# A change to a kernel

A Trainium2 kernel in raw Bass. Each change is traced through the code before it is run; then its result is given, and at the end why.

## The inputs

From the reference program:

~~~python
D_MODEL = 2048
BATCH = 1
SEQ = 128
DEPTH = 2
DEC_BATCH = 1
DEC_SEQ = 128
PAST_LEN = 128
GRID_W = 64
N_MIXERS = 2
N_HEADS = 16
HEAD_DIM = D_MODEL // N_HEADS
NA_ROWS_MAX = 8
NA_COLS = 16
RPB_R = 2 * NA_ROWS_MAX - 1
RPB_C = 2 * NA_COLS - 1
S5_CH = 16
S5_GROUPS = D_MODEL // S5_CH
S5_P = 64
Q_BLOCK = 128
EPS = 1e-6
DT_MIN = 0.001
DT_MAX = 0.1
kernel_name = "hybrid_na_s5_prefix_denoise_step"
_drawn_inputs = setup_inputs
def setup_inputs(seed: int = 0) -> dict:
    key = jax.random.key(seed)
    ks = jax.random.split(key, 32)
    f32 = jnp.float32
    d = D_MODEL
    sd = d ** -0.5
    def nrm(k, shape, s=1.0):
        return jax.random.normal(k, shape, f32) * s
    n_idx = jnp.arange(S5_P, dtype=f32)
    return {
        "x_prompt": nrm(ks[0], (BATCH, SEQ, d)),
        "x_sample": nrm(ks[1], (DEC_BATCH, DEC_SEQ, d)),
        "cache_l0_k": nrm(ks[2], (DEC_BATCH, PAST_LEN, N_HEADS, HEAD_DIM)),
        "cache_l0_v": nrm(ks[3], (DEC_BATCH, PAST_LEN, N_HEADS, HEAD_DIM)),
        "state_l1_s5": nrm(ks[4], (DEC_BATCH, 2, 2, S5_GROUPS, S5_P), 0.5),
        "c": nrm(ks[5], (DEC_BATCH, d)),
        "c_ctx": nrm(ks[6], (d,)),
        "l0_norm_g": 1.0 + nrm(ks[7], (d,), 0.1),
        "l0_w_ada": nrm(ks[8], (d, 3 * d), 0.5 * sd),
        "l0_b_ada": nrm(ks[9], (3 * d,), 0.01),
        "l0_w_in": nrm(ks[10], (d, 4 * d), sd),
        "l0_rpb": nrm(ks[11], (N_HEADS, RPB_R, RPB_C), 0.1),
        "l0_w_out": nrm(ks[12], (d, d), sd),
        "l1_norm_g": 1.0 + nrm(ks[13], (d,), 0.1),
        "l1_w_ada": nrm(ks[14], (d, 3 * d), 0.5 * sd),
        "l1_b_ada": nrm(ks[15], (3 * d,), 0.01),
        "l1_w_in": nrm(ks[16], (d, 2 * d), sd),
        "l1_a_re": -0.5 + nrm(ks[17], (2, S5_GROUPS, S5_P), 0.01),
        "l1_a_im": jnp.pi * n_idx + nrm(ks[18], (2, S5_GROUPS, S5_P), 0.01),
        "l1_log_dt": jax.random.uniform(ks[19], (2, S5_GROUPS), f32,
                                        minval=math.log(DT_MIN), maxval=math.log(DT_MAX)),
        "l1_b_re": nrm(ks[20], (2, S5_GROUPS, S5_P, S5_CH), (2.0 * S5_CH) ** -0.5),
        "l1_b_im": nrm(ks[21], (2, S5_GROUPS, S5_P, S5_CH), (2.0 * S5_CH) ** -0.5),
        "l1_c_re": nrm(ks[22], (2, S5_GROUPS, S5_CH, S5_P), (2.0 * S5_P) ** -0.5),
        "l1_c_im": nrm(ks[23], (2, S5_GROUPS, S5_CH, S5_P), (2.0 * S5_P) ** -0.5),
        "l1_d": nrm(ks[24], (d,)),
        "l1_w_glu": nrm(ks[25], (d, d), sd),
        "l1_b_glu": nrm(ks[26], (d,), 0.01),
        "l1_w_out": nrm(ks[27], (d, d), sd),
        "final_norm_g": 1.0 + nrm(ks[28], (d,), 0.1),
    }
def setup_inputs(seed=0):
    import zlib
    import numpy as np
    out = dict(_drawn_inputs(seed))
    spreads = {}
    factors = {'cache_l0_k': 2.937,
     'l0_b_ada': 4.257,
     'l0_rpb': 64.0,
     'l1_b_ada': 3.047,
     'l1_a_re': 20.615,
     'l1_b_glu': 64.0,
     'l1_c_re': 3.219,
     'l1_c_im': 3.234}
    for name, (base, spread) in spreads.items():
        noise = np.random.default_rng([zlib.crc32(name.encode()), seed]).standard_normal(out[name].shape)
        drawn = base * np.exp(spread * noise) if base else spread * noise
        out[name] = __import__('jax').numpy.asarray(drawn.astype(out[name].dtype))
    for name, factor in factors.items():
        out[name] = (out[name] * factor).astype(out[name].dtype)
    return out
~~~

## The kernel

This version passes the check below. Parts that the changes do not touch are left out, as marked.

~~~python
import math
from contextlib import ExitStack
import concourse.bass as bass
from concourse import mybir
import numpy as np
F32 = mybir.dt.float32
F32R = mybir.dt.float32r
ALU = mybir.AluOpType
ACT = mybir.ActivationFunctionType
AX = mybir.AxisListType.X
P = 128
D = 2048
KT = D // P
NS = 2
BN = 512
CK = 4
NCK = KT // CK
NH = 16
HB = BN // P
EPS = 1e-6
QSCALE = float(P) ** -0.5
GRID_W, NA_COLS, NA_ROWS = 64, 16, 8
NEG = -1e30
S5G, S5P, S5C = 128, 64, 16
CH = 4
NCH = P // CH
M2 = NS * NCH
NW = 4
NR = 16
GW = 2 * NR
NDL = 2 * CH - 1
B_IN0, B_OUT0, B_IN1, B_GLU, B_OUT1, B_END = 0, 16, 20, 28, 32, 36
A_EARLY = 8
UB = 2 * NCK
NU = B_END * UB
AHEAD = 3
TG = KT // 2
STAGES = (B_IN0, B_OUT0, B_IN1, B_GLU, B_OUT1)
EARLY = (("ada", 0), ("ada", 1), ("ada", 2), ("ada", 3), ("b", 0), ("ada", 4), ("band", 0), ("ada", 5), ("b", 1), ("band", 1), ("ada", 6), ("b", 2), ("band", 2), ("ada", 7), ("b", 3), ("band", 3))
ROUND = 1.5 * 2.0 ** 23
TWO_PI_HI = 6.28125
TWO_PI_LO = 2 * math.pi - TWO_PI_HI
def ada_beside(b):
    if 0 <= b < 12:
        return 8 + b
    if B_OUT0 <= b < B_OUT0 + 4:
        return 20 + b - B_OUT0
    return None
S5_BESIDE = (("u", 0, UB * 22 + 1, 2), ("S", 0, UB * 22 + 3, 9), ("u", 1, UB * 23 + 4, 2), ("S", 1, UB * 23 + 6, 9),
             ("u", 2, UB * 25 + 2, 2))
SCAN_FROM = (UB * 23 + 4, UB * 24 + 7)
SCAN_LAG = 20
def s5_beside(k):
    return next(((step, w, k - first) for step, w, first, n in S5_BESIDE if first <= k < first + n), (None, 0, 0))
def is_gate(a):
    return a % 12 >= 8
def fins(b):
    return sum(1 + is_gate(ada_beside(x)) for x in range(b) if ada_beside(x) is not None)
def fin_bank(b):
    return 4 if b == B_IN1 else 7
def ada_order(b):
    return sum(ada_beside(x) is not None for x in range(b))
def build(nc, d):
    with ExitStack() as ctx:
        K = 1024
        def at(name, shape, off, dt=F32):
            return nc.alloc_sbuf_tensor_at(name, shape, dt, offset=16512 + off)
        def sem(name):
            return ctx.enter_context(nc.semaphore(name))
        raw = at("raw", [P, 4, CK * BN], 0)
        whi = at("whi", [P, 4, 2, BN], 32 * K, F32R)
        wlo = at("wlo", [P, 4, 2, BN], 48 * K, F32R)
        araw = at("araw", [P, 2, CK * BN], 64 * K)
        xhi = at("xhi", [P, KT, NS, P], 80 * K, F32R)
        xlo = at("xlo", [P, KT, NS, P], 96 * K, F32R)
        X = at("X", [P, NS, D], 112 * K)
        gate = at("gate", [P, NS, D], 128 * K)
        WA = at("WA", [P, NS, D], 144 * K)
        m = 160 * K
        ident = at("ident", [P, P], m)
        perm = at("perm", [P, P], m + 512)
# ... lines 82 to 85 left out
        gT = at("gT", [P, 2, KT], m + 6 * K + 512)
        shT = at("shT", [P, 2, KT, NS], m + 6 * K + 768)
        gsT = at("gsT", [P, 2, KT, NS], m + 7 * K + 256)
        condT = at("condT", [P, KT, NS], m + 7 * K + 512)
        stat = at("stat", [P, 32], m + 7 * K + 640)
# ... lines 91 to 119 left out
        py = at("py", [P, 2, CH, S5G], ar + 24 * K)
# ... lines 121 to 143 left out
        Y = at("Y", [P, NS, D], 112 * K)
# ... lines 145 to 147 left out
        ps = ctx.enter_context(nc.psum_tensor("ps", [P, 8, BN], F32))
        band_d = nc.dram_tensor("band_scratch", (NW, 4, 4, 2, S5C, NDL * S5C), F32).ap()
        bt_d = nc.dram_tensor("btab_scratch", (NW, P, NR * 2 * P), F32).ap()
        ct_d = nc.dram_tensor("ctab_scratch", (NW, P, 2, CH, GW, S5C), F32).ap()
        u_d = nc.dram_tensor("u_scratch", (NS * P, D), F32).ap()
        x_keep = nc.dram_tensor("x_keep", (P, NS * D), F32).ap()
        gate_keep = nc.dram_tensor("gate_keep", (P, NS * D), F32).ap()
        y_d = nc.dram_tensor("y_scratch", (NS * P, D), F32).ap()
        s_const, s_pole, s_par, s_x = sem("const_in"), sem("poles_in"), sem("params_in"), sem("x_in")
        s_raw = [sem(f"raw_in{i}") for i in range(4)]
        s_araw = [sem(f"araw_in{i}") for i in range(2)]
        s_hi, s_lo, s_wused = sem("w_hi"), sem("w_lo"), sem("w_used")
        s_ada0, s_ada1 = sem("ada_early_used"), sem("ada_used")
        s_cz, s_cond, s_adasb = sem("cond_zero"), sem("cond_ready"), sem("ada_sb")
        s_adaE, s_adaEout = sem("ada_early_fin"), sem("ada_early_out")
        s_adafin, s_adaout, s_bg = sem("ada_fin"), sem("ada_out"), sem("bgate_in")
        s_evA, s_evV = sem("acc_evacuated_act"), sem("acc_evacuated_dve")
        s_tp, s_taff, s_xhi, s_xlo = sem("t_pe"), sem("t_affine"), sem("x_hi"), sem("x_lo")
        s_dve, s_act, s_pool = sem("dve_order"), sem("act_order"), sem("pool_order")
        s_ang, s_exp, s_pow, s_pbpy = sem("s5_angles"), sem("s5_exp"), sem("s5_powers"), sem("pb_py")
        s_btm, s_btT, s_bs, s_bsout = sem("b_table"), sem("b_tr"), sem("b_staged"), sem("b_stored")
        s_ctm, s_ends, s_bbm = sem("c_table"), sem("c_ends"), sem("bb_ready")
        s_ctout = [sem(f"c_stored{i}") for i in range(2)]
        s_band, s_bandsb, s_bandd, s_bandout = sem("band_pe"), sem("band_sb"), sem("band_d"), sem("band_stored")
        s_attin, s_kvout = sem("att_in"), sem("kv_out")
        s_qT, s_qTsb, s_kT, s_kTsb = sem("qT_pe"), sem("qT_sb"), sem("kT_pe"), sem("kT_sb")
        s_sc, s_sub, s_prob, s_rs = sem("scores"), sem("scores_shifted"), sem("probs"), sem("row_sums")
        s_pT, s_pTsb, s_pv, s_og = sem("pT_pe"), sem("pT_sb"), sem("pv"), sem("gated_o")
        s_x2in, s_stat, s_rstd, s_xn = sem("x_again"), sem("square_sums"), sem("rstd"), sem("x_normed")
        s_ubout = [sem(f"u_stored{i}") for i in range(2)]
        s_u2, s_u2p, s_zero = sem("u2_in"), sem("u2_ordered"), sem("zeros")
        s_uT, s_uTsb = sem("uT_pe"), sem("uT_sb")
        s_bt = [sem(f"btab_in{i}") for i in range(2)]
        s_bth = [sem(f"b_half_in{i}") for i in range(2)]
        s_kept, s_back, s_kdz = sem("x_gate_kept"), sem("x_gate_back"), sem("kd_zero")
        s_hyf, s_factors = sem("hy_forward"), sem("scan_factors")
        s_ct, s_kd = [[sem(f"{x}{i}") for i in range(2)] for x in ("ctab_in", "kd_in")]
        s_h0 = sem("h0_in")
        s_S, s_Ssb, s_ST, s_STsb = sem("S_pe"), sem("S_sb"), sem("ST_pe"), sem("ST_sb")
        s_scan, s_hy, s_y, s_ysb = sem("scan"), sem("hy"), sem("y_pe"), sem("y_sb")
        s_yout, s_yin = [[sem(f"{x}{i}") for i in range(NW)] for x in ("y_stored", "y_in")]
        s_yz = sem("y_times_z")
        s_fs, s_fsT, s_fso = sem("fin_state"), sem("fin_T"), sem("fin_sb")
        s_mag = sem("s5_mag")
        s_vec, s_gsig, s_g = sem("vectors_in"), sem("glu_sig"), sem("gated_y")
        s_x2, s_fin, s_out, s_stout = sem("x2"), sem("final"), sem("y_out"), sem("state_out")
        block = ctx.enter_context(nc.Block())
        def utf(w):
            return (utf01, utf23)[w // 2][:, w % 2]
        def wait_evacuated(eng, b):
            if b < B_OUT0:
                eng.wait_ge(s_evA, NS * (b + 1))
            elif b < B_IN1:
                eng.wait_ge(s_evV, NS * (b - B_OUT0 + 1))
            elif b < B_GLU:
                eng.wait_ge(s_evA, NS * (B_OUT0 + b - B_IN1 + 1))
            else:
                eng.wait_ge(s_evV, NS * (B_IN1 - B_OUT0 + b - B_GLU + 1))
        def chain(eng, s):
            n = [0]
            def mark(ins):
                n[0] += 1
                ins.then_inc(s, 1)
                eng.wait_ge(s, n[0])
            return mark
        @block.sync
        def _(sp):
            for name, dst in (("condT", condT), ("ident", ident), ("perm", perm), ("selbc", selbc),
                              ("sel2", sel2), ("bT", bT), ("gT", gT)):
                sp.dma_start(dst[:], d[name]).then_inc(s_const, 16)
            for e in range(A_EARLY * NCK):
                if e >= 4:
                    sp.wait_ge(s_ada0, e - 3)
                sp.dma_start(raw[:, e % 4], d["wada"][e // NCK, :, e % NCK]).then_inc(s_raw[e % 4], 16)
            def half_b_table(n):
                if n == 0:
                    sp.wait_ge(s_bsout, 16 * NW)
                    for ri in range(2):
                        sp.wait_ge(s_ctout[ri], 16 * NW)
                    sp.wait_ge(s_bandout, 128 * NW)
                    sp.wait_ge(s_ada1, NCK * ada_order(B_END))
                if n >= 2:
                    sp.wait_ge(s_S, NR // 2 * (n - 1))
                half = NR // 2 * 2 * P
                sp.dma_start(bth[:, n % 2].rearrange("p r i c -> p (r i c)"),
                             bt_d[n // 2, :, n % 2 * half:(n % 2 + 1) * half]).then_inc(s_bth[n % 2], 16)
            def load_tables():
                def b_table(w):
                    sp.dma_start(btab[:, w % 2].rearrange("p r i c -> p (r i c)"), bt_d[w]).then_inc(s_bt[w % 2], 16)
                def y_tables(w):
                    sp.dma_start((ctab0, ctab1)[w % 2][:], ct_d[w]).then_inc(s_ct[w % 2], 16)
                    for e in range(2):
                        for s in range(CH):
                            p0 = e * CH * S5C + s * S5C
                            k0 = (CH - 1 - s) * S5C
                            sp.dma_start(kd[p0:p0 + S5C, w % 2, :, e * 64:e * 64 + 64],
                                         band_d[w, :, :, e].rearrange("q j c k -> c (q j) k")[:, :, k0:k0 + 64]).then_inc(s_kd[w % 2], 16)
# ... lines 245 to 284 left out
        def _(pool):
# ... lines 286 to 328 left out
            for hb in range(NH // HB):
                if hb >= 1:
                    pool.wait_ge(s_pv, hb)
                for name, dst in (("bias", bias_b), ("kcT", kc_b), ("vc", vc_b)):
                    pool.dma_start(dst[:], d[name][hb]).then_inc(s_attin, 16)
                if hb == 0:
                    pool.dma_start(bgate[:], d["bgate"][0].partition_broadcast(P)).then_inc(s_bg, 16)
                for i, name in ((1, "new_k"), (2, "new_v")):
                    pool.wait_ge(s_evA, NS * (4 * hb + i + 1))
                    pool.dma_start(d[name][:, hb * BN:(hb + 1) * BN], qkvz[:, i, 0]).then_inc(s_kvout, 16)
                    if hb == 0:
                        pool.wait_ge(s_adaout, 2 * i)
                        pool.dma_start(bgate[:], d["bgate"][i].partition_broadcast(P)).then_inc(s_bg, 16)
                if hb == 0:
                    pool.wait_ge(s_adaout, 6)
                    pool.dma_start(bgate[:], d["bgate"][3].partition_broadcast(P)).then_inc(s_bg, 16)
            pool.wait_ge(s_adaout, 8)
            pool.dma_start(bgate[:], d["bgate"][4].partition_broadcast(P)).then_inc(s_bg, 16)
            pool.wait_ge(s_og, 8)
            pool.wait_ge(s_kvout, 16 * 8)
            for st in range(NS):
                pool.dma_start(X[:, st], d["x"][st]).then_inc(s_x2in, 16)
            pool.dma_start(h0[:], d["h0"]).then_inc(s_h0, 16)
            for i in range(1, 4):
                pool.wait_ge(s_adaout, 16 + 2 * i)
                pool.dma_start(bgate[:], d["bgate"][4 + i].partition_broadcast(P)).then_inc(s_bg, 16)
            pool.wait_ge(s_x2, 4)
            pool.dma_start(x_keep, X[:].rearrange("p s c -> p (s c)")).then_inc(s_kept, 16)
            pool.wait_ge(s_adaout, fins(B_END))
            pool.dma_start(gate_keep, gate[:].rearrange("p s c -> p (s c)")).then_inc(s_kept, 16)
            seq(nc.gpsimd.memset(utf01[:], 0.0))
            nc.gpsimd.memset(utr[:], 0.0).then_inc(s_zero, 1)
            def store_u(w):
                wait_evacuated(pool, B_IN1 + w)
                for st in range(NS):
                    pool.dma_start(u_d[st * P:(st + 1) * P, w * BN:(w + 1) * BN], ub[:, w % 2, st]).then_inc(s_ubout[w % 2], 16)
                pool.wait_ge(s_ubout[w % 2], 32 * (w // 2 + 1))
# ... lines 366 to 403 left out
            pool.dma_start(gfin[:], d["g_fin"].partition_broadcast(P)).then_inc(s_vec, 16)
            pool.wait_ge(s_tp, 4 * TG)
            pool.wait_ge(s_yz, 1)
            pool.dma_start(X[:].rearrange("p s c -> p (s c)"), x_keep).then_inc(s_back, 16)
# ... lines 408 to 414 left out
        def _(pe):
            mm = nc.tensor.matmul
            tr = nc.tensor.transpose
            def ada_chunk(bank, rhs, c):
                for j in range(CK):
                    last = mm(ps[32 * j:32 * j + 32, bank], cT32[:, c * CK + j], rhs[:, j * BN:(j + 1) * BN],
                              start=c == 0, stop=c == NCK - 1)
                return last
            def ada_columns(a, out):
                for i in range(4):
                    last = mm(out[:, 2 * i:2 * i + 2], adasb[:, a % 2, i * P:(i + 1) * P], sel2[:],
                              start=True, stop=True)
                return last
            pe.wait_ge(s_const, 16 * 7)
            pe.wait_ge(s_cond, 1)
            def ada_early(a):
                if a >= 2:
                    pe.wait_ge(s_adasb, a - 1)
                for c in range(NCK):
                    pe.wait_ge(s_raw[c], 16 * (a + 1))
                    last = ada_chunk(4 if a % 2 == 0 else 1, raw[:, c], c)
                    last.then_inc(s_ada0, 1)
            def b_tables(w):
                pe.wait_ge(s_btm, 2 * (w + 1))
                for i in range(NR // 2):
                    n = w * 8 + i
                    if n >= 2:
                        pe.wait_ge(s_bs, n - 1)
                    for r in range(2):
                        for ri in range(2):
                            c0 = (2 * r + ri) * P
                            last = tr(ps[:, 5 + n % 2, c0:c0 + P],
                                      bt[:, ri, 2 * i + r].rearrange("p e c -> p (e c)"), ident[:])
                    last.then_inc(s_btT, 1)
# ... lines 449 to 478 left out
            pe.wait_ge(s_bs, 32)
            pe.wait_ge(s_adaEout, 1)
            def transposed(i, g):
                n = TG * i + g
# ... lines 483 to 487 left out
                if g >= AHEAD:
                    pe.wait_ge(s_xlo, n - AHEAD + 1)
                for k in range(2):
                    for st in range(NS):
# ... lines 492 to 494 left out
            def unit(b, u):
                k0 = UB * b + u
                if b in STAGES:
                    pe.wait_ge(s_xlo, TG * STAGES.index(b) + u + 1)
                if u == 0 and b >= 2:
                    wait_evacuated(pe, b - 2)
# ... lines 501 to 510 left out
            def q_or_k(src, dst_bank, s):
                for st in range(NS):
                    for h in range(HB):
                        last = tr(ps[:, dst_bank + st, h * P:(h + 1) * P], src[:, st, h * P:(h + 1) * P], ident[:])
                last.then_inc(s, 1)
            def attention(hb, b, u):
# ... lines 517 to 526 left out
                if (j, u) == (2, 7):
                    pe.wait_ge(s_kTsb, 2 * (hb + 1))
                    pe.wait_ge(s_attin, 48 * (hb + 1))
                    pe.wait_ge(s_adaout, fins(b))
                    for h in range(HB):
                        c = slice(h * P, (h + 1) * P)
# ... lines 533 to 536 left out
                if (j, u) == (3, 6):
                    pe.wait_ge(s_prob, 3 * (hb + 1))
                    pe.wait_ge(s_adaout, fins(b))
                    for i in range(3):
                        for h in range(HB):
# ... lines 542 to 553 left out
            def modulation(b, u):
                a0 = ada_beside(b - 1)
                a1 = ada_beside(b)
                if a0 is not None and u == 2:
                    pe.wait_ge(s_adasb, A_EARLY + ada_order(b))
                    if fins(b - 1) > 0:
                        pe.wait_ge(s_adaout, fins(b - 1))
                    if b % 4 == 3 and b < B_OUT0:
                        pe.wait_ge(s_sub, 3 * (b // 4 + 1))
                    elif 4 <= b < B_OUT0:
                        pe.wait_ge(s_pTsb, 3 * (b // 4))
                    if is_gate(a0):
# ... lines 566 to 568 left out
                    last.then_inc(s_adafin, 1)
                if a0 is not None and u == 4 and is_gate(a0):
                    pe.wait_ge(s_adaout, fins(b - 1) + 1)
                    mm(ps[:, fin_bank(b)], selbc[:, 1], adasb[:, a0 % 2], start=True, stop=True).then_inc(s_adafin, 1)
                if a1 is not None and u % 2 == 1:
                    c = u // 2
                    if c == 0:
# ... lines 576 to 595 left out
            def s5_sums(w, j):
                if j == 0:
                    pe.wait_ge(s_uTsb, 8 * (w + 1))
                    if w == 0:
                        pe.wait_ge(s_adaout, fins(B_END))
                    if w >= 2:
                        pe.wait_ge(s_bt[w % 2], 16)
                for r in (2 * j, 2 * j + 1) if j < NR // 2 else ():
                    n = NR // 2 * w + j
                    if n >= 2 and r % 2 == 0:
                        pe.wait_ge(s_Ssb, n - 1)
                    if w < 2:
# ... lines 608 to 647 left out
            for b in range(B_END):
                if b == B_OUT0:
                    pe.wait_ge(s_og, 8)
                if b == B_GLU:
# ... lines 652 to 669 left out
                if b in STAGES:
                    for g in range(AHEAD):
                        transposed(STAGES.index(b), g)
                for u in range(UB):
                    if b in STAGES and u + AHEAD < TG:
                        transposed(STAGES.index(b), u + AHEAD)
                    unit(b, u)
                    if b < B_OUT0:
                        attention(b // 4, b, u)
                    modulation(b, u)
                    step, w, i = s5_beside(UB * b + u)
                    if step == "u":
                        s5_transposed(w, 2 * i)
                        s5_transposed(w, 2 * i + 1)
                    elif step == "S":
                        s5_sums(w, i)
        @block.scalar
        def _(act):
# ... lines 688 to 692 left out
            def square_sums(src, c, junk, before):
                for st in range(NS):
                    if before + st > 0:
                        act.wait_ge(s_stat, before + st)
                    af(junk(st), src[:, st, c * BN:(c + 1) * BN], ACT.Square,
                       accum_out=stat[:, 24 + NS * c + st:25 + NS * c + st]).then_inc(s_stat, 1)
            def junk_bank(st):
                return ps[:, 2]
            def junk_wa(st):
                return WA[:, st, 0:BN]
            def scale_rows(i, src, dst):
                act.wait_ge(s_rstd, 2 * i + 1)
                af(stat[:, 8 * i + 4:8 * i + 6], stat[:, 8 * i + 2:8 * i + 4], ACT.Sqrt).then_inc(s_stat, 1)
                act.wait_ge(s_rstd, 2 * i + 2)
                for c in range(NCK):
                    cols = slice(c * BN, (c + 1) * BN)
                    for st in range(NS):
                        last = af(dst[:, st, cols], src[:, st, cols], ACT.Copy, scale=stat[:, 8 * i + 6 + st:8 * i + 7 + st])
                    last.then_inc(s_xn, 1)
            act.wait_ge(s_pole, 16 * 3)
# ... lines 713 to 715 left out
            af(tmp[:, 9], tmp[:, 8], ACT.Sin)
            af(tmp[:, 10], tmp[:, 8], ACT.Sin, scale=0.5).then_inc(s_mag, 1)
            act.wait_ge(s_pow, 1)
            fwd, bwd = slice(0, S5P), slice(S5P, P)
# ... lines 720 to 723 left out
            def adasb_early(a):
                act.wait_ge(s_ada0, NCK * (a + 1))
                af(adasb[:, a % 2], ps[:, 4 if a % 2 == 0 else 1], ACT.Copy).then_inc(s_adasb, 1)
# ... lines 727 to 739 left out
            def store_bands(w):
                act.wait_ge(s_bandd, 4 * (w + 1))
                for j in range(4):
                    for e in range(2):
                        p0 = 32 * j + 16 * e
                        act.dma_start(band_d[w, :, j, e].rearrange("q c k -> c q k"),
                                      bands[p0:p0 + 16, :, e].rearrange("p q k c -> p q (k c)")).then_inc(s_bandout, 16)
# ... lines 747 to 754 left out
                    act.wait_ge(s_band, n + 1)
                    bank = ps[:, (7, 3)[n % 2]]
                    af(bands[:, q, :, CH - 1:NDL], bank[:, 0:P].rearrange("p (e k c) -> p e k c", e=2, c=S5C), ACT.Copy)
                    af(bands[:, q, :, 0:CH - 1], bank[:, P:2 * P].rearrange("p (e k c) -> p e k c", e=2, c=S5C)[
                        :, :, 0:CH - 1], ACT.Copy).then_inc(s_bandsb, 1)
            for step, n in EARLY:
                if step == "ada":
                    adasb_early(n)
                    if n == 2:
                        act.wait_ge(s_x, 32)
                        for c in range(NCK):
                            square_sums(WA, c, junk_bank, NS * c)
                elif step == "b":
                    b_staged(n)
                else:
                    bands_staged(n)
                    if n == 0:
                        act.wait_ge(s_stat, 8)
                        scale_rows(0, WA, WA)
            store_bands(NW - 1)
            def split(k):
                g = k // 2
                if k == 0:
                    act.wait_ge(s_btT, NW * NR // 2)
                    act.wait_ge(s_ends, NW)
                    act.wait_ge(s_ctm, 2 * NW)
                act.wait_ge(s_raw[g % 4], 16 * (A_EARLY * NCK // 4 + g // 4 + 1))
                if k >= 4:
                    act.wait_ge(s_wused, k - 3)
                src = raw[:, g % 4, (k % 2) * 2 * BN:(k % 2 + 1) * 2 * BN]
                af(whi[:, k % 4].rearrange("p k c -> p (k c)"), src, ACT.Copy).then_inc(s_hi, 1)
            def high(i, g):
                n = TG * i + g
                if (i, g) == (0, 0):
                    act.wait_ge(s_ctm, 2 * NW)
                act.wait_ge(s_tp, n + 1)
                if i in (0, 2):
                    act.wait_ge(s_taff, TG * (i // 2) + g + 1)
                af(xhi[:, 2 * g:2 * g + 2].rearrange("p k s c -> p (k s c)"), ps[:, 5 + n % 3], ACT.Copy).then_inc(s_xhi, 1)
            def evacuate_in0(b):
                hb, j = b // 4, b % 4
                if b == 0:
                    for ri in range(2):
                        act.wait_ge(s_ctout[ri], 16 * NW)
                    act.wait_ge(s_ends, NW)
                if hb >= 1:
                    if j == 0:
                        act.wait_ge(s_qT, hb)
                    elif j == 1:
                        act.wait_ge(s_kT, hb)
                        act.wait_ge(s_kvout, 32 * hb)
                    elif j == 2:
                        act.wait_ge(s_pv, hb)
                        act.wait_ge(s_kvout, 32 * hb)
                    else:
                        act.wait_ge(s_og, 2 * hb)
                for st in range(NS):
                    af(qkvz[:, j, st], ps[:, 2 * (b % 2) + st], ACT.Silu if j == 3 else ACT.Copy).then_inc(s_evA, 1)
            def attention(hb, j, u):
                if (j, u) == (1, 3):
                    if hb == 0:
                        act.wait_ge(s_bsout, 16 * NW)
                        act.wait_ge(s_bandout, 128 * NW)
                    act.wait_ge(s_qT, hb + 1)
                    if hb >= 1:
                        act.wait_ge(s_sc, hb)
                    for st in range(NS):
                        af(qT[:, st], ps[:, 5 + st], ACT.Copy, scale=QSCALE).then_inc(s_qTsb, 1)
                if (j, u) == (2, 3):
                    act.wait_ge(s_kT, hb + 1)
                    for st in range(NS):
                        af(kT[:, st], ps[:, 5 + st], ACT.Copy).then_inc(s_kTsb, 1)
                if (j, u) == (3, 1):
                    for i in range(3):
# ... lines 829 to 836 left out
            def s5_transposed(w, i):
                act.wait_ge(s_uT, 4 * w + i + 1)
                if i == 0:
                    act.wait_ge(s_zero, 1 + w // 2)
                if i == 1 and w >= 1:
                    act.wait_ge(s_S, NR * w)
                for e in range(2):
                    h = slice(e * M2, (e + 1) * M2)
                    dst = (utf(w) if i % 2 == 0 else utr)[h]
                    dst = dst.rearrange("p (g v) m -> p v g m", g=2)[:, 4 * (i // 2):4 * (i // 2) + 4, :, h]
                    af(dst, ps[h, 5 + i % 2].rearrange("p (v g m) -> p v g m", v=4, g=2), ACT.Copy).then_inc(s_uTsb, 1)
            def s5_sums(w, j):
                if j < NR // 2:
# ... lines 850 to 853 left out
                    af(ss[:].rearrange("p r c -> p (r c)"), ps[:, (4, 7)[n % 2]], ACT.Copy).then_inc(s_Ssb, 1)
                if j == 1 and w == 0:
                    act.wait_ge(s_kept, 32)
                    act.wait_ge(s_xn, 8)
                if j == 1 and w >= 2:
                    act.wait_ge(s_hy, 2 * (w - 1))
                    act.wait_ge(s_hyf, 2 * (w - 1))
# ... lines 861 to 865 left out
            def s5_backward(w):
                act.wait_ge(s_scan, w + 1)
                act.wait_ge(s_wused, UB * B_GLU)
                if w >= 2:
                    act.wait_ge(s_y, 4 * (w - 1))
                src = sb[:, w % 2].rearrange("p k i x -> p i x k")
                for ri in range(2):
                    dst = hy[S5P:P, w % 2, ri]
                    af(dst[:, :, NCH - 1], h0[S5P:P, w, ri], ACT.Copy)
                    af(dst[:, :, 0:NCH - 1], src[S5P:P, ri, :, 0:NCH - 1][:, :, ::-1], ACT.Copy).then_inc(s_hy, 1)
# ... lines 876 to 892 left out
            for k in range(-4, NU):
                if k + 4 < NU and not 0 <= k + 4 - UB * B_GLU < 4:
                    split(k + 4)
                b, u = k // UB, k % UB
                if b in STAGES and u + AHEAD < TG:
                    high(STAGES.index(b), u + AHEAD)
                if k >= 0 and u == 0 and ada_beside(b - 1) is not None:
                    a = ada_beside(b - 1)
                    act.wait_ge(s_ada1, NCK * ada_order(b))
                    if ada_order(b) > 2:
                        act.wait_ge(s_adafin, fins(b - 1))
                    af(adasb[:, a % 2], ps[:, 4], ACT.Copy).then_inc(s_adasb, 1)
                if 0 <= b < B_OUT0:
                    attention(b // 4, b % 4, u)
                step, w, i = s5_beside(k)
                if step == "u":
                    s5_transposed(w, 2 * i)
                    s5_transposed(w, 2 * i + 1)
                elif step == "S":
                    s5_sums(w, i)
                if u == UB - 1:
                    if 0 <= b < B_GLU and not B_OUT0 <= b < B_IN1:
                        act.wait_ge(s_wused, UB * (b + 1))
                    if 0 <= b < B_OUT0:
                        evacuate_in0(b)
                    if B_IN1 <= b < B_IN1 + NW:
# ... lines 919 to 926 left out
                    if B_IN1 + NW <= b < B_GLU:
                        c0 = (b - B_IN1 - NW) * BN
                        for st in range(NS):
                            af(WA[:, st, c0:c0 + BN], ps[:, 2 * (b % 2) + st], ACT.Silu).then_inc(s_evA, 1)
                    if B_OUT0 <= b < B_IN1 or b >= B_OUT1:
                        n = b - B_OUT0 if b < B_IN1 else 4 + b - B_OUT1
                        act.wait_ge(s_x2, n + 1)
                        square_sums(X, b % 4, junk_wa, 9 * (1 + n // 4) + NS * (n % 4))
# ... lines 935 to 955 left out
                    if B_GLU <= b < B_OUT1:
                        for st in range(NS):
                            n = NS * (b - B_GLU) + st
                            act.wait_ge(s_evV, NS * (B_IN1 - B_OUT0) + n + 1)
                            if n >= 2:
                                act.wait_ge(s_g, n - 1)
                            af(tg[:, 2 + st], tg[:, st], ACT.Sigmoid).then_inc(s_gsig, 1)
                    if b + 1 in STAGES:
                        for g in range(AHEAD):
                            high(STAGES.index(b + 1), g)
            act.wait_ge(s_stat, 26)
            scale_rows(2, X, WA)
        @block.vector
        def _(dve):
# ... lines 970 to 984 left out
            def mean_squares(i):
                ss_, ms, root, inv = (stat[:, 8 * i + j:8 * i + j + 2] for j in (0, 2, 4, 6))
                dve.wait_ge(s_stat, 9 * i + 8)
                seq(nc.vector.tensor_reduce(ss_, stat[:, 24:32].rearrange("p (c s) -> p s c", s=NS), AX, ALU.add))
                ts(ms, ss_, 1.0 / D, EPS, ALU.mult, ALU.add).then_inc(s_rstd, 1)
                dve.wait_ge(s_stat, 9 * i + 9)
                nc.vector.reciprocal(inv, root).then_inc(s_rstd, 1)
# ... lines 992 to 1023 left out
            def times(out, f, v):
                return tt(out, f.unsqueeze(2).to_broadcast([P, S5G, S5C]), v, ALU.mult)
            times(m1g, f_re, bre[:])
            seq(times(m2g, f_im, bim[:]))
# ... lines 1028 to 1032 left out
            dve.wait_ge(s_pbpy, 1)
            def table(out, pw, v_re, v_im, w, done):
                gs = slice(w * GW, (w + 1) * GW)
                for_c = done is s_ctm
                def prod(dst, a, v):
                    a, v = a[:, :, gs], v[:, gs]
                    if for_c:
                        return tt(dst[:].rearrange("p (t g c) -> p t g c", t=CH, c=S5C),
                                  a.unsqueeze(3).to_broadcast([P, CH, GW, S5C]),
                                  v.unsqueeze(1).to_broadcast([P, CH, GW, S5C]), ALU.mult)
                    return tt(dst[:].rearrange("p (g t c) -> p g t c", t=CH, c=S5C),
                              a.rearrange("p t g -> p g t").unsqueeze(3).to_broadcast([P, GW, CH, S5C]),
                              v.unsqueeze(2).to_broadcast([P, GW, CH, S5C]), ALU.mult)
                def shaped(x):
                    return x[:] if for_c else x[:].rearrange("p (e r t c) -> p e r (t c)", e=2, t=CH, c=S5C)
                for ri in range(2):
                    prod(m1, pw[:, 0], (v_re, v_im)[ri])
                    seq(prod(m2, pw[:, 1], (v_im, v_re)[ri]))
                    if w >= 1 and for_c:
                        dve.wait_ge(s_ctout[ri], 16 * w)
                        dve.wait_ge(s_band, 4 * w)
                    if ri == 0:
                        last = tt(out[0], shaped(m1), shaped(m2), ALU.subtract)
                    elif for_c:
                        last = nc.vector.scalar_tensor_tensor(out[1], shaped(m1), -1.0, shaped(m2), ALU.mult, ALU.subtract)
                    else:
                        last = tt(out[1], shaped(m1), shaped(m2), ALU.add)
                    last.then_inc(done, 1)
                    dve.wait_ge(done, 2 * w + ri + 1)
            def add_diagonals(w):
                for q in range(4):
                    n = 4 * w + q
                    dve.wait_ge(s_bandsb, n + 1)
                    diag = bands[:, q, :, CH - 1]
                    back = ps[:, (7, 3)[n % 2], P:2 * P].rearrange("p (e k c) -> p e k c", e=2, c=S5C)[:, :, CH - 1]
                    seq(tt(diag, diag, back, ALU.add))
                    tt(diag, diag, dm[:, n], ALU.add).then_inc(s_bandd, 1)
# ... lines 1070 to 1079 left out
            add_diagonals(NW - 1)
            def shift_or_scale(src, lay, a0, kt0, nk, done):
                nb = (nk + 3) // 4
                for isc in range(2):
# ... lines 1084 to 1086 left out
                    val = src[isc]
                    bias = bT[:, a:a + nb].rearrange("p a i -> p (a i)").unsqueeze(2).to_broadcast([P, nk, NS])
                    if isc == 0:
                        last = tt(shT[:, lay, kt0:kt0 + nk], val, bias, ALU.add)
                    else:
                        t = modt[:, 0:nk * NS].rearrange("p (k s) -> p k s", s=NS)
                        seq(tt(t, val, bias, ALU.add))
                        gain = gT[:, lay, kt0:kt0 + nk].unsqueeze(2).to_broadcast([P, nk, NS])
                        last = nc.vector.scalar_tensor_tensor(gsT[:, lay, kt0:kt0 + nk], t, 1.0, gain, ALU.add, ALU.mult)
                last.then_inc(done, 1)
            dve.wait_ge(s_adaE, 1)
            cols = [ps[:, 0, 32 * i:32 * i + 32].rearrange("p (k s) -> p k s", s=NS) for i in range(2)]
            shift_or_scale(cols, 0, 0, 0, KT, s_adaEout)
            dve.wait_ge(s_adaEout, 1)
            def split(k):
                g = k // 2
                if k == 0:
                    dve.wait_ge(s_btT, NW * NR // 2)
                dve.wait_ge(s_hi, k + 1)
                if k >= 4:
                    dve.wait_ge(s_wused, k - 3)
                src = raw[:, g % 4, (k % 2) * 2 * BN:(k % 2 + 1) * 2 * BN]
                tt(wlo[:, k % 4].rearrange("p k c -> p (k c)"), src,
                   whi[:, k % 4].rearrange("p k c -> p (k c)").bitcast(F32), ALU.subtract).then_inc(s_lo, 1)
            def modulated(i, g):
                n = TG * i + g
                lay = i // 2
                dve.wait_ge(s_tp, n + 1)
                for k in range(2):
                    for st in range(NS):
                        kt = 2 * g + k
                        x = ps[:, 5 + n % 3, (2 * k + st) * P:(2 * k + st + 1) * P]
                        last = ts(x, x, gsT[:, lay, kt, st:st + 1], shT[:, lay, kt, st:st + 1], ALU.mult, ALU.add)
                last.then_inc(s_taff, 1)
            def low(i, g):
                n = TG * i + g
                dve.wait_ge(s_xhi, n + 1)
                tt(xlo[:, 2 * g:2 * g + 2].rearrange("p k s c -> p (k s c)"), ps[:, 5 + n % 3],
                   xhi[:, 2 * g:2 * g + 2].rearrange("p k s c -> p (k s c)").bitcast(F32), ALU.subtract).then_inc(s_xlo, 1)
            def by_head(x):
                return x.rearrange("p (h c) -> p h c", h=HB)
            def over_keys(x):
                return x.unsqueeze(2).to_broadcast([P, HB, P])
            def attention(hb, j, u):
                if (j, u) == (3, 0):
# ... lines 1132 to 1158 left out
            def modulation(b, u):
                a0 = ada_beside(b - 1)
                if a0 is None or not (u == 3 or u == 5 and is_gate(a0)):
                    return
                part = (u - 3) // 2
                dve.wait_ge(s_adafin, fins(b - 1) + part + 1)
                i = a0 % 4
                if is_gate(a0):
                    dve.wait_ge(s_bg, 16 * (4 * (a0 // 12) + i + 1))
                    if a0 >= 12:
                        wait_evacuated(dve, b - 1)
                    tt(gate[:, part, i * BN:(i + 1) * BN], ps[:, fin_bank(b)], bgate[:], ALU.add).then_inc(s_adaout, 1)
                else:
                    val = ps[:, fin_bank(b), 0:4 * NS].rearrange("p (k s) -> p k s", s=NS)
                    scale = a0 % 12 >= 4
                    shift_or_scale((None, val) if scale else (val, None), a0 // 12, a0 - 4 * scale, 4 * i, 4, s_adaout)
            def residual(b, lay, buf):
                c0 = b % 4 * BN
                dve.wait_ge(s_wused, UB * (b + 1))
                for st in range(NS):
                    tt(buf[:, st], ps[:, 2 * (b % 2) + st], gate[:, st, c0:c0 + BN], ALU.mult).then_inc(s_evV, 1)
                wait_evacuated(dve, b)
                for st in range(NS):
                    last = tt(X[:, st, c0:c0 + BN], X[:, st, c0:c0 + BN], buf[:, st], ALU.add)
                last.then_inc(s_x2, 1)
                dve.wait_ge(s_x2, b % 4 + 1 + 4 * lay)
            def scan(*steps):
                chains = []
                for i, (w, k) in enumerate(steps):
                    if k == 0:
                        dve.wait_ge(s_STsb, 8 * (w + 1))
                        if w == 0:
                            dve.wait_ge(s_h0, 16)
                    now = h0[:, w].rearrange("p i x -> p i x") if k == 0 else sb[:, w % 2, k - 1]
                    last = tt((t12, t12b)[w % 2][:], coef[:, w], now.unsqueeze(2).to_broadcast([P, 2, 2, 2 * GW]), ALU.mult)
                    chains.append((sb[:, w % 2, k], (t12, t12b)[w % 2]))
                seq(last)
                for half in range(2):
                    for nxt, t in chains:
                        last = tt(nxt, nxt, t[:, half], ALU.add)
                    seq(last)
            def scanned(w):
                fin = sb[:, w % 2, NCH - 1].rearrange("p i (r e s) -> p i e r s", e=2, s=NS)
                for e in range(2):
                    g0 = w * GW + e * NR
                    last = nc.vector.tensor_copy(fs[:, :, g0:g0 + NR], fin[:, :, e, :, 0])
                last.then_inc(s_scan, 1)
            def s5_forward(w):
                dve.wait_ge(s_scan, w + 1)
                dve.wait_ge(s_wused, UB * B_GLU)
                if w >= 2:
                    dve.wait_ge(s_y, 4 * (w - 1))
                src = sb[:, w % 2].rearrange("p k i x -> p i x k")
                for ri in range(2):
                    dst = hy[0:S5P, w % 2, ri]
                    nc.vector.tensor_copy(dst[:, :, 0], h0[0:S5P, w, ri])
                    nc.vector.tensor_copy(dst[:, :, 1:NCH], src[0:S5P, ri, :, 0:NCH - 1]).then_inc(s_hyf, 1)
            for k in range(-4, NU):
                if k + 4 < NU and not 0 <= k + 4 - UB * B_GLU < 4:
                    split(k + 4)
                b, u = k // UB, k % UB
                if b in STAGES and u + AHEAD < TG:
                    i = STAGES.index(b)
                    if i in (0, 2):
                        modulated(i, u + AHEAD)
                    low(i, u + AHEAD)
                if k >= 0:
                    modulation(b, u)
                due = [(w, k - SCAN_FROM[w]) for w in range(2) if 0 <= k - SCAN_FROM[w] < NCH and k < UB * B_GLU]
                if due:
                    scan(*due)
                    if due[0] == (0, NCH - 1):
                        scanned(0)
                if k == UB * B_GLU:
                    wait_evacuated(dve, B_GLU - 1)
                    for w in range(NW):
                        dve.wait_ge(s_yin[w], 16)
                    for st in range(NS):
                        last = tt(WA[:, st], WA[:, st], Y[:, st], ALU.mult)
                    last.then_inc(s_yz, 1)
                    dve.wait_ge(s_yz, 1)
                if 0 <= b < B_OUT0:
                    attention(b // 4, b % 4, u)
                if u == UB - 1:
                    if B_OUT0 <= b < B_IN1:
                        if b == B_OUT0:
                            dve.wait_ge(s_x2in, 32)
                        residual(b, 0, pr)
                    if b == B_IN1 - 1:
                        mean_squares(1)
                    if b == B_GLU - 1:
                        s5_forward(0)
                        for c in range(k + 1 - SCAN_FROM[1], NCH):
                            scan((1, c))
                        scanned(1)
                        s5_forward(1)
                        for c in range(NCH + SCAN_LAG):
                            scan(*(([(2, c)] if c < NCH else []) + ([(3, c - SCAN_LAG)] if c >= SCAN_LAG else [])))
                            if c == NCH - 1:
                                scanned(2)
                                s5_forward(2)
                        scanned(3)
                        s5_forward(3)
                        for j in range(4):
                            split(UB * B_GLU + j)
                    if B_GLU <= b < B_OUT1:
                        c0 = (b - B_GLU) * BN
                        dve.wait_ge(s_wused, UB * (b + 1))
                        dve.wait_ge(s_vec, 32)
                        for st in range(NS):
                            n = NS * (b - B_GLU) + st
                            if n >= 2:
                                dve.wait_ge(s_gsig, n - 1)
                            tt(tg[:, st], ps[:, 2 * (b % 2) + st], bglu[:, c0:c0 + BN], ALU.add).then_inc(s_evV, 1)
                        for st in range(NS):
                            n = NS * (b - B_GLU) + st
                            dve.wait_ge(s_gsig, n + 1)
                            g_ = WA[:, st, c0:c0 + BN]
                            tt(g_, g_, tg[:, 2 + st], ALU.mult).then_inc(s_g, 1)
                    if b == B_OUT1:
                        dve.wait_ge(s_back, 32)
                    if b >= B_OUT1:
                        residual(b, 1, tg)
                    if b + 1 in STAGES:
                        i = STAGES.index(b + 1)
                        if i == 0:
                            dve.wait_ge(s_band, 4 * NW)
                            for ri in range(2):
                                dve.wait_ge(s_ctout[ri], 16 * NW)
                        if i in (0, 2):
                            for g in range(AHEAD):
                                modulated(i, g)
                        for g in range(AHEAD):
                            low(i, g)
            mean_squares(2)
            for c in range(NCK):
                cols = slice(c * BN, (c + 1) * BN)
                dve.wait_ge(s_xn, 8 + c + 1)
                for st in range(NS):
                    last = tt(X[:, st, cols], WA[:, st, cols], gfin[:, cols], ALU.mult)
                last.then_inc(s_fin, 1)
_OUTS = {"y": (NS, P, D), "new_k": (P, D), "new_v": (P, D), "new_state": (2, 2, S5G, S5P)}
def _blocks(w):
    n = w.shape[1] // BN
    v = w.reshape(NCK, CK, P, n, BN).transpose(3, 2, 0, 1, 4)
    return v.reshape(n, P, NCK, CK * BN)
def _lay_out(i):
    f = np.float32
    w_in0 = _blocks(i["l0_w_in"]).reshape(4, 4, P, NCK, CK * BN).transpose(1, 0, 2, 3, 4).reshape(16, P, NCK, CK * BN)
    out = {
        "x": np.stack([i["x_prompt"][0], i["x_sample"][0]]),
        "w": np.concatenate([w_in0, _blocks(i["l0_w_out"]), _blocks(i["l1_w_in"]), _blocks(i["l1_w_glu"]),
                             _blocks(i["l1_w_out"])]),
        "wada": np.concatenate([_blocks(i["l0_w_ada"]), _blocks(i["l1_w_ada"])]),
        "condT": np.stack([i["c_ctx"], i["c"][0]]).reshape(NS, KT, P).transpose(2, 1, 0),
        "gT": np.stack([i["l0_norm_g"], i["l1_norm_g"]]).reshape(2, KT, P).transpose(2, 0, 1),
        "bT": np.stack([i["l0_b_ada"], i["l1_b_ada"]]).reshape(24, 4, P).transpose(2, 0, 1),
        "bgate": np.concatenate([i["l0_b_ada"][2 * D:], i["l1_b_ada"][2 * D:]]).reshape(8, BN),
        "b_glu": i["l1_b_glu"],
        "g_fin": i["final_norm_g"],
        "ident": np.eye(P, dtype=f),
        "kcT": i["cache_l0_k"][0].reshape(P, 4, HB, P).transpose(1, 3, 2, 0).reshape(4, P, BN),
        "vc": i["cache_l0_v"][0].reshape(P, 4, BN).transpose(1, 0, 2),
        "are": i["l1_a_re"].transpose(0, 2, 1).reshape(P, S5G),
        "aim": i["l1_a_im"].transpose(0, 2, 1).reshape(P, S5G),
        "ldt": np.repeat(i["l1_log_dt"][:, None], S5P, axis=1).reshape(P, S5G),
        "bre": i["l1_b_re"].transpose(0, 2, 1, 3).reshape(P, S5G, S5C),
# ... lines 1326 to 1341 left out
    ok = (k % GRID_W >= c0) & (k % GRID_W < c0 + NA_COLS)
    bias = np.where(ok[None], i["l0_rpb"][:, dr, dc], f(NEG))
    out["bias"] = bias.reshape(4, HB, P, P).transpose(0, 2, 1, 3).reshape(4, P, BN)
    skip = i["l1_d"].reshape(NW, 2, 4, 4, S5C)
    dm = np.zeros((4, 2, S5C, NW, 4, 2, S5C), f)
# ... lines 1347 to 1350 left out
    st = i["state_l1_s5"][0].reshape(2, 2, NW, 2, NR, S5P)
    h0 = np.zeros((2, S5P, NW, 2, NR, 2, NS), f)
    h0[..., 1] = st.transpose(0, 5, 2, 1, 4, 3)
    out["h0"] = h0.reshape(P, NW, 2, 2 * GW)
    return {name: np.ascontiguousarray(a) for name, a in out.items()}
def kernel(**inputs):
    import concourse.bacc as bacc
# ... lines 1358 to 1360 left out
    d = {name: nc.dram_tensor("in_" + name, a.shape, mybir.dt.from_np(a.dtype), kind="ExternalInput").ap()
         for name, a in arrays.items()}
    for name, shape in _OUTS.items():
        d[name] = nc.dram_tensor("out_" + name, shape, F32, kind="ExternalOutput").ap()
    build(nc, d)
    r = run_bass_kernel_spmd(nc, [{"in_" + name: a for name, a in arrays.items()}], core_ids=[0]).results[0]
    y = r["out_y"]
    return (y[0:1], y[1:2], r["out_new_k"].reshape(1, P, NH, P), r["out_new_v"].reshape(1, P, NH, P),
            r["out_new_state"].reshape(1, 2, 2, S5G, S5P))
~~~

## The check

Each version is built for the chip and then run in the instruction-level simulator with its race detector on. The run must end, and the outputs must be finite and agree with the reference within bounds. A version can fail by a data race, a semaphore race, a deadlock, NaN or inf, wrong values, a read of memory that it has not written, or a refusal by the build. The simulator fills memory that was never written with NaN and refuses most reads of bytes that still belong to an earlier tile.

## Change 1, to the kernel above

~~~diff
--- before.py
+++ after.py
@@ -41,8 +41,8 @@
 TWO_PI_HI = 6.28125
 TWO_PI_LO = 2 * math.pi - TWO_PI_HI
 def ada_beside(b):
-    if 0 <= b < 12:
-        return 8 + b
+    if B_IN0 <= b < B_OUT0 and b % 4 != 2:
+        return 8 + b - (b + 1) // 4
     if B_OUT0 <= b < B_OUT0 + 4:
         return 20 + b - B_OUT0
     return None
~~~

### Trace

1. The diff has one hunk. `ada_beside` drops the branch `0 <= b < 12 -> 8 + b` for `B_IN0 <= b < B_OUT0 and b % 4 != 2 -> 8 + b - (b + 1) // 4`. It feeds `ada_order`, `fins`, both `modulation` functions and Act's `adasb` evacuation. It touches PSUM banks 4 and `fin_bank(b)`, `adasb`, `bgate`, s_ada1, s_adasb, s_adafin, s_adaout and s_bg.

2. The mapping by hand: b=0,1,3,4 give 8,9,10,11; b=5,7,8,9 give 12,13,14,15; b=11,12,13,15 give 16,17,18,19; b=16..19 still give 20..23. Each of 8..23 appears once and in order. `ada_order(16)` = 12 and `ada_order(B_END)` = 16, as before. `fins(16)` = 4*2 + 8 = 16, so `s_adaout, 16 + 2 * i` still counts correctly.

3. Does the gap break the `adasb` hand-over? Act copies bank 4 at u=0 of block b when `ada_beside(b - 1)` exists, after `s_ada1 >= NCK*ada_order(b)`. For b=4: order 3, s_ada1 >= 12, s_adafin >= fins(3) = 4, which is what blocks 1 and 2 produced. Slot a%2 = 0 held a=8, finished in block 1. The counts hold.

4. Can the gates starve on `bgate`? Gates now finish in blocks 1, 2, 4 and 5. Pool loads row 1 after s_adaout 2, row 2 after 4, row 3 after 6; DVE asks for s_bg 16*(i+1). Row 3 is issued once block 4 finishes, and block 5 needs it. Pool's hb=1 loads come after that and serve scores in block 6, so no wait cycle forms here.

5. Do the new finishing blocks 13 and 14 meet attention in bank 7? PE waits `s_pTsb, 3 * (b // 4)` = 9 for both, and at (2,7) it waits `s_adaout, fins(b)`, so block 14's finish is ordered before that point. Blocks 3, 7, 11 and 15 now finish nothing. The attention bodies are partly left out; the printed waits cover these blocks.

6. Block 16 newly has a0 = `ada_beside(15)` = 19, a non-gate; before, it was None. `fin_bank(16)` returns 7. But 16 = B_OUT0 is in STAGES, and the stage transposes use `ps[:, 5 + n % 3]`, as read by `high` and `low`. With n = 8 + g, bank 7 holds g = 0, 3 and 6. Only B_IN1 has the exception of bank 4.

7. Run PE through block 16. Before u=0: g=0,1,2 into banks 7,5,6. At u=0: g=3 (n=11) into bank 7. At u=1: g=4, bank 5. At u=2: g=5 (n=13, bank 6), whose wait is s_xlo >= 11; `unit(16, 2)` also asks s_xlo >= 8+2+1 = 11. Then `modulation` finishes a=19 into bank 7; its call line is left out, but DVE reads the result at `ps[:, fin_bank(b), 0:4 * NS]`.

8. Is n=11 out of bank 7 by then? Its last reader is DVE's `low(1, 3)`, which raises s_xlo to 12; PE has asked only for 11. The other printed waits are s_adasb >= 8+12 = 20 and s_adaout >= fins(15) = 15. Act issues `high(1, 3)` before the `adasb` copy that makes 20, and ScalarE is strict FIFO, so Act's read comes first. DVE's `low(1, 3)` merely waits for s_xhi >= 12 and may run beside or after that copy; s_adasb says nothing of it. s_adaout 15 came from earlier blocks. The `elif 4 <= b < B_OUT0` wait does not apply at b=16, and concerns s_pTsb anyway.

9. Could the weight split carry the order? DVE issues `split(130)` at k=126, ahead of `low(1, 3)` at k=128, so s_lo for unit (16,2) gives no cover. Some lines of `transposed`, `unit` and `modulation` are left out; none printed asks s_xlo for 12. PE's write and DVE's read of bank 7 are therefore unordered. The Trainium skill's PSUM page says a TensorE write and a VectorE read on one bank and quadrant collide, without arbitration.

10. Later in the block there is a second fault. At u=3 PE's `transposed(1, 6)` (n=14) writes bank 7 again. DVE at k=131 runs `low(1, 6)`, which needs that transpose through s_xhi >= 15, before `modulation(16, 3)` reads bank 7. Layer 1's scale columns 12..15 would thus be taken from transposed activations: finite wrong values in `gsT`, on every schedule.

11. Ranking: the unordered bank 7 access at u=2 is met before the overwritten columns at u=3, and a race detector should report it whatever the timing. The overwrite would give wrong values if the race were missed. The forecast is a data race in PSUM bank 7 during block 16.

Verdict before the run: it fails with a data race (chance of passing: 4 in 100).

### Result

The version failed with a data race.

~~~text
PsumBankConflict: PSUM bank conflict (core 0): PE WRITE(ps) and the earlier DVE READ(ps) both use PSUM bank 7, partitions 0-31, and nothing orders them: the earlier instruction is DVE instruction #400 and engine PE is only synchronized with DVE instructions through #398.
Prior Instruction I-9938 : DVE TensorTensor wait:S[x_hi]>=12 out=[dt.float32r@xlo_54_set+1536:[[4096, 128], [1, 512]]] in=[dt.float32@ps_set+3584:[[4096, 128], [1, 512]], dt.float32@xhi_53_set+1536:[[4096, 128], [1, 512]]] op=AluOpType.subtract  update:S[x_lo]++1
Current Instruction I-4233 :  PE Matmult wait:S[ada_out]>=15 out=[dt.float32@ps_set+3584:[[4096, 128], [1, 2]]] in=[dt.float32@sel2_62_set:[[2, 128], [1, 2]], dt.float32@adasb_71_set+512:[[1024, 128], [1, 128]]] start_tensor_calc=True stop_tensor_calc=True tile_size=(128, 128) tile_position=(0, 0) 
~~~

## Trying a fix

Steps 6 to 9 found this fault. DVE #400, waiting x_hi>=12, is `low(1, 3)` reading bank 7; the PE matmul waiting ada_out>=15 finishes a=19 there, and PE is synchronized only through #398. A repair needs a bank free of transposes and, unlike bank 4, of a=20's open sum: bank 2, until block 17.

~~~diff
--- before.py
+++ after.py
@@ -58,4 +58,6 @@
     return sum(1 + is_gate(ada_beside(x)) for x in range(b) if ada_beside(x) is not None)
 def fin_bank(b):
+    if b == B_OUT0:
+        return 2
     return 4 if b == B_IN1 else 7
 def ada_order(b):
@@ -499,4 +501,6 @@
                 if u == 0 and b >= 2:
                     wait_evacuated(pe, b - 2)
+                if u == 0 and b == B_OUT0 + 1:
+                    pe.wait_ge(s_adaout, fins(B_OUT0))
                 pe.wait_ge(s_lo, k0 + 1)
                 s = k0 % 4
~~~

Block 15's bank 2 is evacuated before Act's `adasb` copy, for which PE waits, and block 16 sums in banks 0 and 1. The new wait for s_adaout 16 puts DVE's read at u=3 before block 17 refills bank 2, and needs nothing from that block. This also removes the overwrite in step 10. The risk is a left-out PE line that names bank 7 directly, or left-out `araw` loads that assume the old blocks. Chance of passing: 82 in 100.

The patched version passed the check.

The pass confirms that block 16's finish no longer meets the stage transposes, and bears out that the left-out PE call uses `fin_bank(b)`, which the forecast left open. The change is kept whole. The added s_adaout wait was not tested alone and looks redundant: `unit(16, 7)` already asks s_xlo for 16, which DVE raises at k=132, after its bank 2 read at k=131. The patched version was not run on a chip.

## Why change 1 failed

The deciding rule is stated by the message and by the Trainium skill's PSUM page: a TensorE write and a VectorE read of one bank and quadrant must be ordered, since hardware does not arbitrate. On a chip, by that page, an overlap raises an error and mostly spoils the data read. Before the change, `ada_beside(15)` was None, so the first finish of these blocks came in block 17, after the stage's transposes.

The trace in hindsight. Steps 6 to 8 decided it: a finish in block 16, its bank, and the count PE had asked of s_xlo. Recounted, `ada_order(16)` is 12, `fins(15)` 15 and `fins(16)` 16, as printed.

The result settles step 9's doubt: no left-out PE line ordered the write after `low(1, 3)`. Step 5 leaned partly on left-out attention lines; the patched version keeps the changed schedule of blocks 0 to 15 and passed with it.

Step 10's overwrite was not seen in a run, but DVE's order holds: `low(1, 6)` needs the transpose into bank 7 before `modulation(16, 3)` reads its columns. In the patched version those columns lie in bank 2, which the transposes do not use.

To carry over. When a change moves work to other blocks of a schedule, list which blocks newly run its later phase, and check each PSUM bank that phase writes against the bank rotation there and the exact semaphore count of its last reader.
